# A change to a kernel

A Trainium2 kernel in raw Bass. Each change is traced through the code before it is run; then its result is given, and at the end why.

## The inputs

From the reference program:

~~~python
D_MODEL = 1024
BATCH = 1
SEQ = 512
DEPTH = 1
HEAD_DIM = 64
N_ATTN_HEADS = 8
N_HGRN_HEADS = 8
ATTN_WIDTH = N_ATTN_HEADS * HEAD_DIM
HGRN_WIDTH = N_HGRN_HEADS * HEAD_DIM
MIX_WIDTH = ATTN_WIDTH + HGRN_WIDTH
IN_PROJ_WIDTH = 3 * ATTN_WIDTH + 4 * HGRN_WIDTH
DILATED_CONFIGS = ((128, 1), (512, 4), (2048, 16))
ATTN_BLOCK = 128
HGRN_CHUNK = 32
N_GROUPS = 4
EXPERTS_PER_GROUP = 8
N_EXPERTS = N_GROUPS * EXPERTS_PER_GROUP
EXPERT_TOP_K = 2
D_EXPERT = 512
MOE_BLOCK = 128
EPS = 1e-6
DEPTH_2 = 2
GRID_W = 64
CTX_LEN = 256
N_EVEN = (DEPTH_2 + 1) // 2
N_ODD = DEPTH_2 // 2
D_FF = 4 * D_MODEL
N_MOD = 6
F32 = jnp.float32
MLA_HEADS = 8
MLA_NOPE = 64
MLA_ROPE = 32
MLA_V = 64
MLA_QK = MLA_NOPE + MLA_ROPE
MLA_Q_RANK = 3 * D_MODEL // 8
MLA_KV_RANK = D_MODEL // 4
ROPE_THETA = 10000.0
Q_BLOCK = 128
GLA_HEADS = 4
GLA_DK = 64
GLA_DV = 128
GLA_GATE_RANK = 16
GLA_GATE_NORM = 16.0
GLA_CHUNK = 64
GDN_HEADS = 8
GDN_DK = 64
GDN_DV = 128
GDN_CONV = 3
GDN_CHUNK = 64
def setup_inputs(seed=0):
    out = dict(first_inputs(seed))
    for name, value in second_inputs(seed + 1).items():
        if name != "x":
            out[name + "_2"] = value
    return out
def setup_inputs(seed=0):
    import zlib
    import numpy as np
    out = dict(_drawn_inputs(seed))
    spreads = {}
    factors = {'b_group': 4.838,
     'b_router': 4.939,
     'norm1_w_2': 2.678,
     'mla_q_norm_2': 8.0,
     'mla_w_uq_2': 3.189,
     'mla_kv_norm_2': 8.0,
     'gla_gate_bias_2': 8.0,
     'gla_o_norm_2': 7.632,
     'gdn_o_norm_2': 27.261,
     'norm2_w_2': 5.972}
    for name, (base, spread) in spreads.items():
        noise = np.random.default_rng([zlib.crc32(name.encode()), seed]).standard_normal(out[name].shape)
        drawn = base * np.exp(spread * noise) if base else spread * noise
        out[name] = jnp.asarray(drawn.astype(out[name].dtype))
    for name, factor in factors.items():
        out[name] = (out[name] * factor).astype(out[name].dtype)
    return out
~~~

## The kernel

This version passes the check below. Parts that the changes do not touch are left out, as marked.

~~~python
from contextlib import ExitStack
import numpy as np
import concourse.bass as bass
from concourse import mybir
class Parts:
    pass
P = 128
D = 1024
KT = D // P
S = 512
CTX = 256
TT = S + CTX
BANK = 512
EPS = 1e-6
HEADS = 8
FP = mybir.dt.float32
# ... lines 17 to 43 left out
    same = lambda n: (i[:, None] // n) == (i[None, :] // n)
# ... lines 45 to 50 left out
    mult = ((dist >= 0) & (dist <= 128)) * 1.0 + ((dist >= 0) & (dist % 4 == 0)) + ((dist >= 0) & (dist % 16 == 0))
# ... lines 52 to 58 left out
    cos, sin = np.ones((P, TT)), np.zeros((P, TT))
    rot = np.zeros((P, 32))
# ... lines 61 to 84 left out
def setup(nc, ctx, d):
    E = Parts()
    E.nc, E.d = nc, d
    E.ps = ctx.enter_context(nc.psum_tensor("ps", [P, 8 * BANK], FP))
    E.bank = lambda b, w=BANK, p=P: E.ps[0:p, b * BANK:b * BANK + w]
    E.hT = ctx.enter_context(nc.sbuf_tensor("hT", [P, KT, TT], FP))
    E.aT = ctx.enter_context(nc.sbuf_tensor("aT", [P, KT, TT], FP))
    E.vcol = ctx.enter_context(nc.sbuf_tensor("vcol", [P, 256], FP))
    E.base = ctx.enter_context(nc.sbuf_tensor("base", [P, 3 * P + 32], FP))
    E.ident, E.ones, E.blk64 = (E.base[:, i * P:(i + 1) * P] for i in range(3))
    E.fold = E.base[:, 3 * P:3 * P + 32]
    E.mod = ctx.enter_context(nc.sbuf_tensor("mod", [P, 2, 6 * KT, 2], FP))
    E.nw = ctx.enter_context(nc.sbuf_tensor("norm_weights", [P, 2, 2, KT, 2], FP))
    E.v = lambda name, i: E.vcol[:, VEC_AT[name] + i:VEC_AT[name] + i + 1]
    def sem(name):
        return nc.alloc_semaphore(name=name)
    E.sem = sem
    E.cst = lambda name: d["cst"][:, CST_AT[name][0]:CST_AT[name][0] + CST_AT[name][1]]
    return E
def opening(E, ring):
    nc, d, sem = E.nc, E.d, E.sem
    rows = (P, N_VEC - P)
    base_in, vec_in, ctx_in, x_in = sem("base_loaded"), sem("vec_loaded"), sem("ctx_loaded"), [sem(f"x_loaded{t}") for t in range(4)]
    vec_turned, x_turned, x_act, x_dve, ctx_turned, squared, rooted, diagonal = (sem(f"open_{x}") for x in (
        "vec_turned", "x_turned", "x_act", "x_dve", "ctx_turned", "squared", "rooted", "diagonal"))
    with ExitStack() as c:
        sb = lambda n, s: c.enter_context(nc.sbuf_tensor(n, s, FP))
        vrow, xr, cr, sq = sb("vec_rows", [P, 2, P]), sb("x_rows", [P, 4, D]), sb("ctx_rows", [P, 2, D]), sb("x_squares", [P, 4, D])
        total, rstd, diag = sb("x_total", [P, 4]), sb("x_rstd", [P, 4]), sb("x_diag", [P, 4, P])
# ... lines 114 to 176 left out
def ring_of(E, c, name, ws, slots=2, at_once=True, room=None, early=0):
# ... lines 178 to 181 left out
    G.loaded = [E.sem(f"{name}_w_loaded{i}") for i in range(slots)]
# ... lines 183 to 198 left out
        self.E, self.T = E, T
        self.squared, self.added = E.sem(f"{name}_squared"), E.sem(f"{name}_squares_added")
# ... lines 201 to 206 left out
    def square(self, act, n):
        if n >= 2:
            act.wait_ge(self.added, max(1, n - 2))
        act.activation(self.square_of(self.E, n, self.T), self.E.hT[:, n, 0:self.T], ACT.Square).then_inc(self.squared, 1)
# ... lines 211 to 220 left out
        sb = lambda n: c.enter_context(E.nc.sbuf_tensor(f"{name}_{n}", [P, KT, T], mybir.dt.float32r))
        self.E, self.T, self.scale, self.shift = E, T, scale, shift
        self.segs = [(0, S)] + ([(S, T)] if T > S else [])
        self.high, self.low = sb("x_high"), sb("x_low")
        self.summed, self.rooted, self.scaled, self.x_high, self.x_low = (E.sem(f"{name}_{x}") for x in (
            "summed", "rooted", "scaled", "x_high", "x_low"))
    def sums(self, pe):
        E = self.E
# ... lines 229 to 232 left out
    def root(self, act):
        E, rstd = self.E, Squares.sum_of(self.E, self.T)
        act.preload_act_table_set("natural_log_exp_and_others")
        act.wait_ge(self.summed, 1)
        act.activation(rstd, E.ps[:, 6 * BANK:6 * BANK + self.T], ACT.Ln, scale=1.0 / D, bias=EPS).then_inc(self.rooted, 1)
        act.wait_ge(self.rooted, 1)
        act.activation(rstd, rstd, ACT.Exp, scale=-0.5).then_inc(self.rooted, 1)
# ... lines 240 to 245 left out
        E, rstd, ns = self.E, Squares.sum_of(self.E, self.T), len(self.segs)
# ... lines 247 to 263 left out
    def root(self, act):
        pass
# ... lines 266 to 270 left out
        E = self.E
# ... lines 272 to 288 left out
        at = lambda k: E.aT[:, k, 0:S]
        self.sums_out, self.log, self.inverse, self.mean, self.root2 = at(5), at(6), at(4), at(3), at(2)
        self.both, self.ctx_root = at(7), E.aT[:, 7, S:TT]
    def sums(self, pe):
        E = self.E
        pe.wait_ge(self.copied, 1)
        for row, bank in ((0, 4), (64, 5)):
            last = pe.matmul(E.bank(bank), E.ones[row:row + 1, :], self.sums_out[row:row + 1, :], start=True, stop=True)
        last.then_inc(self.summed, 1)
    def root(self, act):
        E = self.E
        act.activation(self.sums_out, E.bank(6), ACT.Copy).then_inc(self.copied, 1)
        act.activation(self.ctx_root, E.bank(7, CTX), ACT.Ln, scale=1.0 / D, bias=EPS).then_inc(self.ctx_rooted, 1)
        act.wait_ge(self.ctx_rooted, 1)
        act.activation(self.ctx_root, self.ctx_root, ACT.Exp, scale=-0.5).then_inc(self.ctx_rooted, 1)
        act.wait_ge(self.summed, 1)
        act.activation(self.log, E.bank(4), ACT.Ln, scale=1.0 / D, bias=EPS).then_inc(self.logged, 1)
        act.wait_ge(self.logged, 1)
        act.activation(self.inverse, self.log, ACT.Exp, scale=-1.0).then_inc(self.squared_root, 1)
        act.activation(self.roots, self.log, ACT.Exp, scale=-0.5).then_inc(self.first_root, 1)
        act.wait_ge(self.ratio, 1)
        act.activation(self.root2, self.mean, ACT.Ln, scale=1.0 / D, bias=EPS).then_inc(self.second_log, 1)
        act.wait_ge(self.second_log, 1)
        act.activation(self.root2, self.root2, ACT.Exp, scale=-0.5).then_inc(self.second_root, 1)
# ... lines 313 to 317 left out
        E = self.E
# ... lines 319 to 321 left out
        E = self.E
# ... lines 323 to 337 left out
        E = self.E
# ... lines 339 to 356 left out
        E = self.E
# ... lines 358 to 366 left out
def gemm(E, name, jobs, banks=8, split=None, ahead=None, normed=None, squares=None, then_fetch=None, then=None, stream=None):
    nc, sem = E.nc, E.sem
    full = sem(f"{name}_bank_full")
    ends, at = [], 0
# ... lines 371 to 373 left out
    freed = {"act": sem(f"{name}_act_freed"), "dve": sem(f"{name}_dve_freed")}
    units = [(j, u) for j, job in enumerate(jobs) for u in job["units"]]
# ... lines 376 to 380 left out
    for u, (j, (_, _, _, part)) in enumerate(units):
# ... lines 382 to 390 left out
        slots, loaded = G.slots, G.loaded
# ... lines 392 to 565 left out
def kn(w):
    return w.rearrange("(k p) n -> p k n", p=P)
def feature_unit(E, x, n0, m, t0, t1, who, ev, kt=KT):
# ... lines 569 to 571 left out
def token_unit(E, x, t0, n, who, ev, kt=KT, pick=None):
# ... lines 573 to 580 left out
def act_copy(dst, func=ACT.Copy, scale=1.0):
# ... lines 582 to 584 left out
def norm(E, name, src, dst, kt, width, T, scale, shift=None, segs=None):
    nc, sem = E.nc, E.sem
    segs = segs or [(0, T)]
    parts = [(0, min(T, BANK))] + ([(BANK, T)] if T > BANK else [])
    squared, summed, rooted, scaled = (sem(f"{name}_{x}") for x in ("squared", "summed", "rooted", "scaled"))
    with nc.sbuf_tensor(f"{name}_sq", [P, 2, T], FP) as sq, nc.sbuf_tensor(f"{name}_rstd", [P, T], FP) as rstd, \
# ... lines 591 to 620 left out
def gated_norm(E, name, o, dst, tiles, T, width, summer, scale, gate, gate_T=None):
    nc, sem = E.nc, E.sem
    squared, summed, rooted, scaled = (sem(f"{name}_{x}") for x in ("squared", "summed", "rooted", "scaled"))
    per = -(-T // BANK)
    parts = [(0, min(T, BANK))] + ([(BANK, T)] if T > BANK else [])
    with nc.sbuf_tensor(f"{name}_sq", [P, 2, T], FP) as sq, nc.sbuf_tensor(f"{name}_rstd", [P, tiles, T], FP) as rstd, \
# ... lines 627 to 660 left out
    turned, act_out, dve_out = (E.sem(f"{name}_{x}") for x in ("turned", "act_out", "dve_out"))
# ... lines 662 to 688 left out
        nc, sem = E.nc, E.sem
        self.E = E
# ... lines 691 to 694 left out
        self.loaded = [sem(f"ada_w_loaded{i}") for i in range(2)]
# ... lines 696 to 725 left out
    def copy(self, act, layer):
        act.wait_ge(self.full, self.BATCH * (layer + 1))
        act.activation(self.rows[:], self.E.bank(7), ACT.Copy).then_inc(self.copied, 1)
# ... lines 729 to 734 left out
        E, b0 = self.E, VEC_AT["ada_b_2"] + 48 * layer
# ... lines 736 to 746 left out
    nc, d, sem = E.nc, E.d, E.sem
    hT, aT = E.hT, E.aT
    with ExitStack() as c:
        sb = lambda n, s: c.enter_context(nc.sbuf_tensor(n, s, FP))
        qkv = sb("a_qkv", [P, 12, S])
        qT, kT, V = (qkv[:, 4 * i:4 * i + 4] for i in range(3))
        H = Parts()
        H.q, later = sb("h_q", [P, 4, S]), sb("h_rest", [P, 2, KT * S])
        H.f, H.i, H.gate, H.key = (later[:, i // 2, 4 * S * (i % 2):4 * S * (i % 2 + 1)].rearrange("p (n t) -> p n t", n=4) for i in range(4))
# ... lines 756 to 802 left out
def resid_gemm(E, name, w, x, T, gate, squares=None, then_fetch=None, then=None, ahead=None):
    segs = [(0, S)] + ([(S, T)] if T > S else [])
# ... lines 805 to 811 left out
    gemm(E, name, [dict(w=kn(w[:, g * 512:(g + 1) * 512]),
                        units=[feature_unit(E, x, n * P, P, a, b, "dve", ev(4 * g + n, s, a, b))
                               for n in range(4) for s, (a, b) in enumerate(segs)]) for g in range(2)],
         split=(x, KT, T), squares=squares, then_fetch=then_fetch, then=then, ahead=ahead)
# ... lines 816 to 1139 left out
                def take(j):
                    act.wait_ge(out, j + 1)
                    act.activation(oT[:, j, :], E.bank(bank_o(j)), ACT.Copy).then_inc(taken, 1)
                    act.wait_ge(taken, j + 1)
                    if j >= 2:
                        act.wait_ge(summed, j - 1)
                    act.activation(sq[:, j % 2, :], oT[:, j, :], ACT.Square).then_inc(squared, 1)
                def root(j):
                    act.wait_ge(summed, j + 1)
                    if j >= 2:
                        act.wait_ge(scaled, j - 1)
                    act.activation(rstd[:, j % 2, :], E.bank(j % 2), ACT.Ln, scale=1.0 / 64, bias=EPS).then_inc(rooted, 1)
                    act.wait_ge(rooted, 2 * j + 1)
                    act.activation(rstd[:, j % 2, :], rstd[:, j % 2, :], ACT.Exp, scale=-0.5).then_inc(rooted, 1)
# ... lines 1154 to 1412 left out
def experts(E, R):
# ... lines 1414 to 1416 left out
    with ExitStack() as c:
# ... lines 1418 to 1432 left out
        with nc.Block() as block:
# ... lines 1434 to 1522 left out
            def _(act):
                n_pass = act.value_load(R.passes[0:1, 0:1], min_val=1, max_val=S // SLOTS)
                def take(par, step, bank=4):
                    act.activation(xg[:, par, 2 * step:2 * step + 2, :], E.bank(bank).rearrange("p (k n) -> p k n", k=2),
                                   ACT.Copy, scale=-1.0).then_inc(xg_out, 1)
# ... lines 1528 to 1625 left out
        last_in, last_out, squared, square_in = (sem(f"exp_last_{n}") for n in ("scattered", "added", "squared", "square_in"))
# ... lines 1627 to 1755 left out
def mlp(E, layer, T, W, end, ring, next_weights):
    nc, d, sem = E.nc, E.d, E.sem
    name = f"mlp{layer}"
    segs = [(0, S)] + ([(S, T)] if T > S else [])
    ns = len(segs)
    CW = D_FF // CHUNKS
    HT, ST, NT = CW // P, CW // MW, MW // P
    STEPS = 2 * ST * CHUNKS
    U = NT * ns
    unit = [(n, s, a, b) for n in range(NT) for s, (a, b) in enumerate(segs)]
# ... lines 1766 to 1883 left out
def even_mixer(E, ring, project):
# ... lines 1885 to 1887 left out
    segs = [(0, S), (S, TT)]
    with ExitStack() as c:
        sb = lambda n, s: c.enter_context(nc.sbuf_tensor(n, s, FP))
        early = ring.ring[:].rearrange("p s n -> p (s n)")
        cq, ckv = early[:, 0:3 * TT].rearrange("p (n t) -> p n t", n=3), early[:, 3 * TT:5 * TT].rearrange("p (n t) -> p n t", n=2)
        kpe = sb("kpe", [P, TT])
        gq, gk, gv, gg, glow = sb("gq", [P, 2, TT]), sb("gk", [P, 2, TT]), sb("gv", [P, 6, 512]), sb("gg", [P, 4, TT]), \
            sb("glow", [32, TT])
        X = Parts()
        X.gate_up, X.masks = sb("gla_gate_up", [32, 2, 256]), early[:, 5 * TT:5 * TT + 2 * P].rearrange("p (z n) -> p z n", z=2)
        X.loaded, X.count = sem("even_loaded"), 80
        gate_dram = nc.dram_tensor("gla_gate", [P, 4, TT], FP).ap()
        def fetch(sp):
            sp.dma_start(X.gate_up[:].rearrange("p z n -> p (z n)"), E.cst("sin")[0:32, 0:512]).then_inc(X.loaded, 16)
            sp.wait_ge(X.loaded, 16)
            for z in range(2):
                sp.dma_start(X.gate_up[16 * z:16 * z + 16, z, :], d["gla_gate_up_2"][0, z]).then_inc(X.loaded, 16)
            sp.dma_start(X.masks[:, 0, :], E.cst("fwd64")).then_inc(X.loaded, 16)
            sp.dma_start(X.masks[:, 1, :], E.cst("bwd64")).then_inc(X.loaded, 16)
# ... lines 1907 to 1916 left out
        def low_unit(a, b):
            def ev(eng, ps):
                eng.wait_ge(normed.latent_out, KT)
                eng.tensor_copy(kpe[64:96, a:b], ps[64:96, :])
                return eng.tensor_copy(glow[:, a:b], ps[0:32, :])
            return feature_unit(E, aT, 0, 96, a, b, "dve", ev)
        turns = [turned_unit(E, [gg[:, n, t * P:(t + 1) * P] for n in range(4)], (2, 3), "act" if t % 2 else "dve",
                             (act_copy if t % 2 else dve_copy)(gv[:, t, :])) for t in range(6)]
        gemm(E, "proj2", [
            dict(w=ws[0], units=feats(0, 3, cq)),
            dict(w=ws[1], units=feats(0, 2, ckv)),
            dict(w=ws[2], units=feats(0, 2, gg[:, 0:2])),
            dict(w=ws[3], units=feats(0, 2, gg[:, 2:4])),
            dict(w=ws[4], units=feats(0, 2, gq, scale=0.125)),
            dict(w=ws[5], units=feats(0, 2, gk) + turns),
        ] + [dict(w=ws[6 + h], units=feats(0, 2, gg[:, 2 * h:2 * h + 2], func=ACT.Silu)) for h in range(2)] + [
            dict(w=ws[8], second=(64, kn(w[:, 640:672])), width=96, units=[low_unit(a, b) for a, b in segs]),
# ... lines 1934 to 1942 stand in the diff
    units = [(j, i, h2, 0 if i < 4 else S) for j in range(4) for i in range(6) for h2 in range(2)]
    n = len(units)
    scored, maxed, exped, inverted, divided, turned, evac_a, evac_v, summed, latent_out, ctx_out = (sem(f"mla_{x}") for x in (
        "scored", "maxed", "exped", "inverted", "divided", "turned", "evac_act", "evac_dve", "summed", "latent_out", "ctx_out"))
    with ExitStack() as c:
        sb = lambda nm, s: c.enter_context(nc.sbuf_tensor(nm, s, FP))
# ... lines 1949 to 1952 left out
        with nc.Block() as block:
# ... lines 1954 to 1957 left out
            def _(pe):
                def scores(u):
# ... lines 1960 to 1966 left out
                    last.then_inc(scored, 1)
# ... lines 1968 to 1997 left out
            def _(act):
# ... lines 1999 to 2004 left out
                def take(u):
                    act.wait_ge(turned, u + 1)
                    if u >= 4:
                        act.wait_ge(summed, u // 2 - 1)
                    L = min(BANK, length(u))
                    act.activation(pT[:, u // 2 % 2, u % 2, 0:L], E.bank(4, L), ACT.Copy).then_inc(evac_a, 1)
# ... lines 2011 to 2026 left out
            def _(dve):
                def largest(u):
                    dve.wait_ge(scored, u + 1)
                    dve.tensor_reduce(neg[:, u:u + 1], score(u, length(u)), AX.X, ALU.max, negate=True).then_inc(maxed, 1)
# ... lines 2031 to 2033 left out
                def take(u):
                    dve.wait_ge(turned, u + 1)
                    if u >= 4:
                        dve.wait_ge(summed, u // 2 - 1)
                    if length(u) > BANK:
                        dve.tensor_copy(pT[:, u // 2 % 2, u % 2, BANK:TT], E.bank(5, TT - BANK)).then_inc(evac_v, 1)
                    else:
                        dve.sem_inc(evac_v, 1)
                for t in range(n + 3):
# ... lines 2043 to 2046 left out
                    if t >= 3:
                        take(t - 3)
# ... lines 2049 to 2053 left out
                    pool.tensor_tensor(p, p, inv[:, u:u + 1].to_broadcast([P, length(u)]), ALU.mult).then_inc(divided, 1)
GLA_C = 64
NCH = TT // GLA_C
# ... lines 2057 to 2063 stand in the diff
    pair_of = lambda i: (ORDER[i] // 2, ORDER[i] % 2)
    segs = [(0, S), (S, TT)]
    own = E.aT[:].rearrange("p k t -> p (k t)")
    St = own.rearrange("p (q s v) -> p q s v", q=4, v=P)
    sq, rstd = lambda n: E.aT[:, n, :], lambda n: E.aT[:, 5 + n, :]
    wide = lambda b: E.ps[:, b * BANK:b * BANK + TT]
    with ExitStack() as c:
# ... lines 2071 to 2077 stand in the diff
        reset = early[:, 0:TT]
        AT = lgB[:].rearrange("p a b t -> p (a b t)")[:, 0:16 * P].rearrange("p (u h i z t) -> p u h i z t", u=2, h=2, i=2, z=2)
        oT = gg
# ... lines 2081 to 2090 stand in the diff
        after_turn = lambda i: range(4 * i + 3, 4 * i + 4)
        pairs = [(j, g) for j in range(2) for g in range(3)]
        n = len(pairs)
        by_dve = lambda f: f >= NQ and (f - NQ) % 2 == 1
        acts_upto = lambda f: sum(not by_dve(x) for x in range(f + 1))
# ... lines 2096 to 2098 left out
        chunk_of = lambda z, step: (step + 8 if step < 4 else step - 4) if z == 0 else 11 - step
        place = lambda z, t: (t if z == 0 else 3 - t) if t < 4 else (t - 4 if z == 0 else 5 - t)
        with nc.Block() as block:
# ... lines 2102 to 2110 stand in the diff
                    if i >= 2:
                        pe.wait_ge(key_act, i - 1)
# ... lines 2113 to 2115 left out
                    for s, (t0, t1) in enumerate(segs):
                        last = pe.matmul(E.bank(b + s, t1 - t0), X.gate_up[:, z, j * P:(j + 1) * P], glow[:, t0:t1], start=True, stop=True)
                    last.then_inc(logit, 1)
                def sums(x, first, count, parts):
                    for k in range(count):
                        pe.wait_ge(squared, first + k + 1)
                        for bank, a, b in parts:
                            last = pe.matmul(E.bank(bank, b - a), E.ones, sq(first + k)[:, a:b], start=(k == 0), stop=(k == count - 1))
                    last.then_inc(summed, 1)
                def fillers(fs):
# ... lines 2126 to 2135 stand in the diff
                            if dves_upto(f - 3):
# ... lines 2137 to 2146 stand in the diff
                    pe.wait_ge(key_mul, i + 1)
                    pe.wait_ge(biased, min(4, i + 2))
# ... lines 2149 to 2151 left out
                def gain(i):
# ... lines 2153 to 2159 left out
                    else:
                        pe.wait_ge(states, i)
                    def part(r, t, at):
# ... lines 2163 to 2176 left out
                def scores(u):
                    j, g = pairs[u]
                    pe.wait_ge(in_mul, 4 * (j + 1))
                    if u >= 2:
                        pe.wait_ge(masked, 2 * (u - 1))
                    elif u == 1:
                        pe.wait_ge(unit_act, acts_upto(len(fill) - 1))
                        pe.wait_ge(unit_dve, dves_upto(len(fill) - 1))
                    for i in range(2):
                        t = 2 * g + i
                        for z in range(2):
                            for h2 in range(2):
                                lo, at = 64 * h2, (2 * i + z) * P
                                last = pe.matmul(E.bank(bank_s(u, h2))[:, at:at + P], ki[lo:lo + 64, 2 * z + j, t * P:(t + 1) * P],
                                                 qd[lo:lo + 64, 2 * z + j, t * P:(t + 1) * P], start=True, stop=True)
                    last.then_inc(scored, 1)
                def outputs(u):
                    j, g = pairs[u]
                    o = lambda h2: E.bank(bank_o(u, h2), 2 * P)
                    pe.wait_ge(masked, 2 * (u + 1))
                    pe.wait_ge(states, 2 * j + 2)
                    if u >= 2:
                        pe.wait_ge(taken, 2 * (u - 1))
                    else:
                        pe.wait_ge(states, 4)
# ... lines 2202 to 2216 left out
                pe.wait_ge(X.loaded, X.count)
                logits(0)
                logits(1)
                sums(cq, 0, 3, [(0, 0, S), (1, S, TT)])
                sums(ckv, 3, 2, [(2, 0, S), (7, S, TT)])
# ... lines 2222 to 2228 left out
                fillers(range(16, len(fill)))
                scores(0)
# ... lines 2231 to 2236 stand in the diff
                def bias(i):
                    act.wait_ge(logit, i + 1)
                    act.activation(lg(i), wide(3 + 2 * i if i < 2 else 3), ACT.Identity, bias=E.v("gla_gate_bias_2", ORDER[i])).then_inc(biased, 1)
                def softplus(i):
# ... lines 2241 to 2243 left out
                    act.activation(B(i), B(i), ACT.Ln, bias=1.0).then_inc(logged, 1)
                def copy_units(fs):
                    for f in fs:
                        if by_dve(f):
                            continue
# ... lines 2249 to 2255 stand in the diff
                for m in range(5):
                    act.activation(sq(m), cq[:, m, :] if m < 3 else ckv[:, m - 3, :], ACT.Square).then_inc(squared, 1)
                act.preload_act_table_set("natural_log_exp_and_others")
                bias(0)
                bias(1)
                act.wait_ge(summed, 1)
                act.activation(rstd(0), wide(0), ACT.Ln, scale=1.0 / 384, bias=EPS).then_inc(rooted, 1)
# ... lines 2263 to 2289 left out
                for u, (j, g) in enumerate(pairs):
                    act.wait_ge(out, u + 1)
                    for h2 in range(2):
                        act.activation(oT[:, 2 * j + h2, 2 * g * P:(2 * g + 2) * P], E.bank(bank_o(u, h2), 2 * P), ACT.Copy).then_inc(taken, 1)
            @block.vector
            def _(dve):
# ... lines 2296 to 2317 left out
                def scale(x, first, count, r, gain):
                    dve.wait_ge(rooted, 2 * r + 2)
                    for k in range(count):
                        dve.scalar_tensor_tensor(out=x[:, k, :], in0=x[:, k, :], scalar=E.v(gain, k), in1=rstd(r), op0=ALU.mult,
                                                 op1=ALU.mult).then_inc(scaled, 1)
                def copy_units(fs):
                    for f in fs:
                        if by_dve(f):
                            dve.wait_ge(unit, f + 1)
                            dve.tensor_copy(V[:, fill[f][1] // P, :], E.bank(f % 3)).then_inc(unit_dve, 1)
                def gained(i, step):
                    z, odd, p = pair_of(i)[0], step % 2, (step % 4 if step < 4 else step - 4) // 2
                    r = odd if z == 0 else 1 - odd
                    at = (7 * BANK + 256 * r if step < 4 else (5 + r) * BANK) + P * p
                    return E.ps[:, at:at + P]
                def state(i):
# ... lines 2334 to 2336 left out
                    dve.tensor_copy(St[:, q, 0, :], gained(i, 0)).then_inc(state_steps, 1)
                    for step in range(1, NCH - 1):
                        dve.wait_ge(state_steps, (NCH - 2) * i + step)
                        ch = chunk_of(z, step)
                        ins = dve.scalar_tensor_tensor(out=St[:, q, step, :], in0=St[:, q, step - 1, :], scalar=dec[:, q, ch:ch + 1],
                                                       in1=gained(i, step), op0=ALU.mult, op1=ALU.add)
                        ins.then_inc(state_steps, 1) if step < NCH - 2 else ins.then_inc(states, 1)
# ... lines 2344 to 2349 left out
                for i in range(4):
                    q, (z, j) = ORDER[i], pair_of(i)
                    dve.wait_ge(key_exp, i + 1)
                    dve.tensor_tensor(lg(i), lg(i), gk[:, j, :], ALU.mult).then_inc(key_mul, 1)
# ... lines 2354 to 2360 left out
                        negate(i + 2)
                    if i == 3:
# ... lines 2363 to 2368 stand in the diff
                        dve.wait_ge(out, u - 1)
                    for h2 in range(2):
# ... lines 2371 to 2403 stand in the diff
                def sums(k):
                    pe.wait_ge(squared, k + 1)
                    if k >= 2:
                        pe.wait_ge(logged, k - 1)
                    for a, b in segs:
# ... lines 2409 to 2501 stand in the diff
def odd_mixer(E, ring, conv_room, project):
    nc, d, sem = E.nc, E.d, E.sem
    w = d["gdn_w_in_2"][0]
    gate_dram = nc.dram_tensor("gdn_gate", [P, KT, S], FP).ap()
    with ExitStack() as c:
        sb = lambda n, s: c.enter_context(nc.sbuf_tensor(n, s, FP))
# ... lines 2508 to 2515 left out
        own = E.aT[:].rearrange("p k t -> p (k t)")
# ... lines 2517 to 2550 left out
class ChunkGates:
# ... lines 2552 to 2573 left out
    def logits(self, pe):
# ... lines 2575 to 2581 left out
        for i in range(2):
            for g in range(2):
                for z in range(2):
                    heads = self.rows[:, i, 8 * z + 4 * g:8 * z + 4 * g + 4].rearrange("o (j a) -> o a j", j=2)
# ... lines 2586 to 2619 left out
    def inputs(self, dve):
# ... lines 2621 to 2623 left out
        for z in range(2):
            ins = dve.tensor_tensor(self.x.rearrange("p s (z n) -> p s z n", z=2)[:, :, z], self.raw[:, :, z, 0, :],
# ... lines 2626 to 2650 left out
def short_conv(E, w, q, k, vc, xh, xl, ring, own, gates, constants):
# ... lines 2652 to 2654 left out
    items = [(piece(q[:, p, :]), S, 64.0) for p in range(4)] + [(k[:, :, p % 2, p // 2, :], TT, 1.0) for p in range(4)]
    sq, rstd = ([own[:, at + TT * i:at + TT * i + TT] for i in range(2)] for at in (3072, 3072 + 2 * TT))
    squared, summed, rooted, used, turned, keys_out = (sem(f"l2_{x}") for x in ("squared", "summed", "rooted", "used", "turned", "keys_out"))
    loaded, ring = ring.loaded, ring.ring[:].rearrange("p s (k n) -> p s k n", k=KT)
    with ExitStack() as c:
# ... lines 2660 to 2666 left out
        with nc.Block() as block:
# ... lines 2668 to 2711 left out
            def _(act):
                def square(e):
                    x_, T, _ = items[e]
                    if e >= 2:
                        act.wait_ge(summed, e - 1)
                    act.activation(piece(sq[e % 2][:, 0:T]), x_, ACT.Square).then_inc(squared, 1)
                def root(e):
                    _, T, scale = items[e]
                    act.preload_act_table_set("natural_log_exp_and_others")
                    act.wait_ge(summed, e + 1)
                    if e >= 2:
                        act.wait_ge(used, e - 1)
                    act.activation(rstd[e % 2][:, 0:T], E.ps[:, 6 * BANK:6 * BANK + T], ACT.Ln, scale=scale, bias=scale * EPS).then_inc(rooted, 1)
                    act.wait_ge(rooted, 2 * e + 1)
                    act.activation(rstd[e % 2][:, 0:T], rstd[e % 2][:, 0:T], ACT.Exp, scale=-0.5).then_inc(rooted, 1)
# ... lines 2727 to 2824 left out
def delta(E, G, O, room, more, gate_dram, project, constants):
    nc, d, sem = E.nc, E.d, E.sem
    with ExitStack() as c:
# ... lines 2828 to 2834 left out
        for p in range(2):
            b = {}
            for i, n in enumerate(names):
                at = 6 * p + i
# ... lines 2839 to 2862 left out
        uu, ws, vna, vnv, ds, st, sg, oo, oadd, gate_in, os_, squared, rooted, normed_p, normed_v, turned = (sem(f"delta_{n}") for n in (
# ... lines 2864 to 2875 left out
        def norm_by(eng, s, c_):
            at = 8 * (s - 8) + 4 * c_
# ... lines 2878 to 3087 left out
                def take(u, l):
                    b = B[u % 2]
                    after(act, m, u, l, 5)
                    after(act, t, u, l, 5)
                    act.activation(both(b["M"]), region(u, 0), ACT.Copy).then_inc(mc[u % 2], 1)
                    act.activation(both(b["T"]), region(u, 1), ACT.Copy).then_inc(tc[u % 2], 1)
# ... lines 3094 to 3293 left out
                def key(u, dst, by, who):
                    for z in range(2):
                        last = tt_(zja(B[u % 2][dst])[:, z], G.kt[:, chunk_at(z, u)],
                                   by[:, u, 4 * z:4 * z + 4].rearrange("p (a j) -> p j a", a=2).unsqueeze(3).to_broadcast([P, 2, 2, 64]))
                    last.then_inc(who[u % 2], 1)
# ... lines 3299 to 3412 left out
~~~

## The check

Each version is built for the chip and then run in the instruction-level simulator with its race detector on. The run must end, and the outputs must be finite and agree with the reference within bounds. A version can fail by a data race, a semaphore race, a deadlock, NaN or inf, wrong values, a read of memory that it has not written, or a refusal by the build. The simulator fills memory that was never written with NaN and refuses most reads of bytes that still belong to an earlier tile.

## Change 1, to the kernel above

~~~diff
--- before.py
+++ after.py
@@ -1934,9 +1934,9 @@
         ], ahead=ring, normed=normed, then_fetch=fetch)
         ahead.close()
         qh, V, X.ukv = sb("mla_q", [P, HEADS, TT]), sb("mla_v", [P, 6, 512]), sb("mla_ukv", [P, 2, HEADS * P])
-        gla_and_queries(E, X, cq, ckv, gq, gk, gv, gg, glow, qh, V, gate_dram)
+        gla_and_queries(E, X, cq, ckv, kpe, gq, gk, gv, gg, glow, qh, V, gate_dram)
         kh = sb("mla_k", [P, HEADS, TT])
-        keys_and_gates(E, X, ckv, kpe, qh, kh, gg, gate_dram)
+        keys_and_gates(E, X, ckv, kpe, kh, gg, gate_dram)
         mla_units(E, qh, kh, V, project)
 def mla_units(E, qh, kh, V, project):
     nc, sem = E.nc, E.sem
@@ -2057,7 +2057,7 @@
 QK = 96
 def step_of(z, ch):
     return (ch + 4 if ch < 8 else ch - 8) if z == 0 else 11 - ch
-def gla_and_queries(E, X, cq, ckv, gq, gk, gv, gg, glow, qh, V, gate_dram):
+def gla_and_queries(E, X, cq, ckv, kpe, gq, gk, gv, gg, glow, qh, V, gate_dram):
     nc, d, sem = E.nc, E.d, E.sem
     C = GLA_C
     ORDER = (0, 2, 1, 3)
@@ -2071,7 +2071,10 @@
         sb = lambda n, s: c.enter_context(nc.sbuf_tensor(n, s, FP))
         dec = sb("gla_dec", [P, 4, NCH])
         lgB, qd, ki = sb("gla_lgB", [P, 2, 2, TT]), sb("gla_qd", [P, 4, TT]), sb("gla_ki", [P, 4, TT])
-        uq = sb("mla_uq", [P, 3, HEADS * QK])
+        uq, trig, rot = sb("mla_uq", [P, 3, HEADS * P]), sb("trig", [P, S]), sb("rot", [P, 32])
+        part = lgB[:].rearrange("p a b t -> p (a b t)")[:, 16 * P:16 * P + 2 * S].rearrange("p (i t) -> p i t", i=2)
+        heads = uq[:].rearrange("p k (h x) -> p (k h) x", x=P)
+        ropes = [kpe[64:96, 0:S]] + [qh[64:96, h, 0:S] for h in range(HEADS)]
         lg, B = (lambda i: lgB[:, 0, i % 2, :]), (lambda i: lgB[:, 1, i % 2, :])
         chunks = lambda t: t.rearrange("p (c t) -> p c t", t=C)
         early = V[:].rearrange("p t n -> p (t n)")
@@ -2081,10 +2084,11 @@
         keys = gg[:].rearrange("p q t -> p (q t)").rearrange("p (i n) -> p i n", n=512)
         (reset_in, w_in, stored, squared, summed, rooted, scaled, logit, biased, negated, exped, logged, sigmoid, cum, ends, expo, key_exp, dec_exp,
          in_exp, key_mul, in_mul, key_turned, key_act, key_dve, half_gains, gains, state_steps, states, unit, unit_act, unit_dve,
-         scored, masked, out, taken, rest) = (sem(f"gla_{n}") for n in (
+         scored, masked, out, taken, rest, uq_in, rotated, trig_in, swapped, with_sin, with_cos, roped) = (sem(f"gla_{n}") for n in (
              "reset_in", "w_in", "gates_stored", "squared", "summed", "rooted", "scaled", "logit", "biased", "negated", "exped", "logged", "sigmoid", "cum", "ends",
              "expo", "key_exp", "dec_exp", "in_exp", "key_mul", "in_mul", "key_turned", "key_act", "key_dve", "half_gains", "gains",
-             "state_steps", "states", "unit", "unit_act", "unit_dve", "scored", "masked", "out", "taken", "rest"))
+             "state_steps", "states", "unit", "unit_act", "unit_dve", "scored", "masked", "out", "taken", "rest",
+             "uq_in", "uq_rotated", "trig_in", "kpe_swapped", "with_sin", "with_cos", "roped"))
         fill = [(h, a, b) for h in range(HEADS) for a, b in segs] + [(None, t * P, t * P + P) for t in range(6)]
         NQ = 2 * HEADS
         before_turn = lambda i: range(4 * i, 4 * i + 3)
@@ -2102,9 +2106,17 @@
             @block.sync
             def _(sp):
                 sp.dma_start(reset, E.cst("reset64")).then_inc(reset_in, 16)
-                sp.dma_start(uq[:], kn(d["mla_w_uq_2"][0])).then_inc(w_in, 16)
+                for k in range(3):
+                    sp.dma_start(uq[:, k, :].rearrange("p (h x) -> p h x", x=P)[:, :, 0:QK],
+                                 d["mla_w_uq_2"][0][k * P:(k + 1) * P, :].rearrange("p (h x) -> p h x", x=QK)).then_inc(uq_in, 16)
                 sp.dma_start(gate_dram, gg[:]).then_inc(stored, 16)
-                sp.dma_start(X.ukv[:], kn(d["mla_w_ukv_2"][0])).then_inc(w_in, 16)
+                for k in range(2):
+                    for part_ in range(2):
+                        sp.dma_start(X.ukv[:, k, 512 * part_:512 * part_ + 512].rearrange("p (h x) -> p h x", x=64),
+                                     d["mla_w_ukv_2"][0][k * P:(k + 1) * P, :].rearrange("p (h x) -> p h x", x=P)[:, :, 64 * part_:64 * part_ + 64]).then_inc(w_in, 16)
+                sp.dma_start(trig[64:96, :], E.cst("cos")[64:96, 0:S]).then_inc(trig_in, 16)
+                sp.dma_start(trig[96:128, :], E.cst("sin")[64:96, 0:S]).then_inc(trig_in, 16)
+                sp.dma_start(rot[64:96, :], E.cst("rot")[64:96, :]).then_inc(trig_in, 16)
             @block.tensor
             def _(pe):
                 def logits(i):
@@ -2126,10 +2138,12 @@
                     for f in fs:
                         h, a, b = fill[f]
                         if f == 0:
-                            pe.wait_ge(w_in, 32)
+                            pe.wait_ge(uq_in, 48)
+                            pe.wait_ge(rotated, 2)
                             pe.wait_ge(scaled, 3)
                             pe.wait_ge(rooted, 4)
                         if f == NQ:
+                            pe.wait_ge(w_in, 64)
                             pe.wait_ge(scaled, 5)
                         if f >= 3:
                             pe.wait_ge(unit_act, acts_upto(f - 3))
@@ -2137,10 +2151,10 @@
                                 pe.wait_ge(unit_dve, dves_upto(f - 3))
                         if h is not None:
                             for k in range(3):
-                                last = pe.matmul(E.bank(f % 3, b - a, QK), uq[:, k, QK * h:QK * (h + 1)], cq[:, k, a:b], start=(k == 0), stop=(k == 2))
+                                last = pe.matmul(E.bank(f % 3, b - a), uq[:, k, P * h:P * (h + 1)], cq[:, k, a:b], start=(k == 0), stop=(k == 2))
                         else:
                             for k in range(2):
-                                last = pe.matmul(E.bank(f % 3), ckv[:, k, a:b], X.ukv[:, k, :].rearrange("p (h x) -> p h x", x=P)[:, :, 64:128],
+                                last = pe.matmul(E.bank(f % 3), ckv[:, k, a:b], X.ukv[:, k, 512:1024],
                                                  start=(k == 0), stop=(k == 1))
                         last.then_inc(unit, 1)
                 def turn_keys(i):
@@ -2231,6 +2245,11 @@
                 for u in range(n):
                     if u + 1 < n:
                         scores(u + 1)
+                    if u == 0:
+                        pe.wait_ge(trig_in, 48)
+                        pe.matmul(E.ps[96:128, 2 * BANK:3 * BANK], rot[64:96, :], kpe[64:96, 0:S], start=True, stop=True).then_inc(swapped, 1)
+                    if u == 1:
+                        pe.wait_ge(with_sin, 1)
                     outputs(u)
             @block.scalar
             def _(act):
@@ -2249,7 +2268,7 @@
                         h, a, b = fill[f]
                         act.wait_ge(unit, f + 1)
                         if h is not None:
-                            ins = act.activation(qh[0:QK, h, a:b], E.bank(f % 3, b - a, QK), ACT.Copy, scale=QK ** -0.5)
+                            ins = act.activation(qh[:, h, a:b], E.bank(f % 3, b - a), ACT.Copy, scale=QK ** -0.5)
                         else:
                             ins = act.activation(V[:, a // P, :], E.bank(f % 3), ACT.Copy)
                         ins.then_inc(unit_act, 1)
@@ -2363,6 +2382,20 @@
                         copy_units(range(16, 18))
                     state(i)
                 copy_units(range(18, len(fill)))
+                def sines(i):
+                    if i >= 2:
+                        dve.wait_ge(roped, i - 1)
+                    if i == 0:
+                        dve.wait_ge(swapped, 1)
+                        dve.wait_ge(trig_in, 48)
+                        dve.tensor_tensor(part[64:96, 0, :], E.ps[96:128, 2 * BANK:3 * BANK], trig[96:128, :], ALU.mult).then_inc(with_sin, 1)
+                    else:
+                        dve.wait_ge(unit_act, acts_upto(2 * (i - 1)))
+                        dve.tensor_tensor(part[64:96, i % 2, :], qh[96:128, i - 1, 0:S], trig[96:128, :], ALU.mult).then_inc(with_sin, 1)
+                def rope(i):
+                    dve.wait_ge(with_sin, i + 1)
+                    dve.wait_ge(with_cos, i + 1)
+                    dve.tensor_tensor(ropes[i], ropes[i], part[64:96, i % 2, :], ALU.add).then_inc(roped, 1)
                 for u in range(n):
                     dve.wait_ge(scored, u + 1)
                     if u >= 2:
@@ -2371,33 +2404,55 @@
                         dve.tensor_tensor(AT[:, u % 2, h2].rearrange("p i z t -> p i (z t)"),
                                           X.masks[:].rearrange("p z t -> p (z t)").unsqueeze(1).to_broadcast([P, 2, 2 * P]),
                                           E.bank(bank_s(u, h2)).rearrange("p (i n) -> p i n", i=2), ALU.mult).then_inc(masked, 1)
+                    if u == 0:
+                        sines(0)
+                    elif u < n - 1:
+                        if u == 1:
+                            rope(0)
+                        for i in (2 * u - 1, 2 * u):
+                            sines(i)
+                        for i in (2 * u - 1, 2 * u):
+                            rope(i)
             @block.gpsimd
             def _(pool):
+                pool.wait_ge(uq_in, 48)
+                part_of = lambda at: heads[:, :, at:at + 32].rearrange("p m (a f) -> p m a f", a=2)
+                pool.tensor_scalar(part_of(96)[:, :, :, 0:8], part_of(64)[:, :, :, 8:16], -1.0, None, ALU.mult).then_inc(rotated, 1)
+                pool.tensor_copy(part_of(96)[:, :, :, 8:16], part_of(64)[:, :, :, 0:8]).then_inc(rotated, 1)
                 for i in range(4):
                     q, j = ORDER[i], pair_of(i)[1]
                     pool.wait_ge(in_exp, 2 * i + 1)
                     pool.tensor_tensor(ki[:, q, :], ki[:, q, :], gk[:, j, :], ALU.mult).then_inc(in_mul, 1)
                     pool.wait_ge(in_exp, 2 * i + 2)
                     pool.tensor_tensor(qd[:, q, :], qd[:, q, :], gq[:, j, :], ALU.mult).then_inc(in_mul, 1)
-def keys_and_gates(E, X, ckv, kpe, qh, kh, oT, gate_dram):
-    nc, d, sem = E.nc, E.d, E.sem
+                pool.wait_ge(trig_in, 48)
+                pool.wait_ge(swapped, 1)
+                pool.wait_ge(in_mul, 8)
+                for i, x in enumerate(ropes):
+                    if i:
+                        pool.wait_ge(with_cos, i)
+                        pool.wait_ge(unit_act, acts_upto(2 * (i - 1)))
+                    pool.tensor_tensor(x, x, trig[64:96, :], ALU.mult).then_inc(with_cos, 1)
+def keys_and_gates(E, X, ckv, kpe, kh, oT, gate_dram):
+    nc, sem = E.nc, E.sem
     segs = [(0, S), (S, TT)]
     sq, rstd, dst = (lambda k: E.aT[:, 6 + k % 2, :]), (lambda k: E.aT[:, k, :]), (lambda k: E.aT[:, 4 + k, :])
     wide = lambda k: E.ps[:, 2 * (k % 2) * BANK:2 * (k % 2) * BANK + TT]
-    units = [(h, a, b) for h in range(HEADS) for a, b in segs]
+    units = [(hp, a, b) for hp in range(HEADS // 2) for a, b in segs]
+    by_act = lambda u: u % 2 == 1
     with ExitStack() as c:
-        sb = lambda n, s: c.enter_context(nc.sbuf_tensor(n, s, FP))
-        cos, sin, rot, part = sb("cos", [P, S]), sb("sin", [P, S]), sb("rot", [P, 32]), sb("rope_part", [P, 2, S])
-        gg = sb("gla_gate_back", [P, 4, TT])
-        gated, gate_in, loaded, squared, summed, logged, rooted, scaled, unit, unit_out, swapped, partner, owned, done = (sem(f"kag_{n}") for n in (
-            "gated", "gate_in", "loaded", "squared", "summed", "logged", "rooted", "scaled", "unit", "unit_out", "swapped", "partner", "own", "done"))
-        items = [kpe[64:96, 0:S]] + [qh[64:96, h, 0:S] for h in range(HEADS)]
+        gg = c.enter_context(nc.sbuf_tensor("gla_gate_back", [P, 4, TT], FP))
+        gate_in, squared, summed, logged, rooted, scaled, unit, out_act, out_dve = (sem(f"kag_{n}") for n in (
+            "gate_in", "squared", "summed", "logged", "rooted", "scaled", "unit", "out_act", "out_dve"))
+        def take(eng, u, copy, freed):
+            hp, a, b = units[u]
+            eng.wait_ge(unit, u + 1)
+            for h2 in range(2):
+                last = copy(kh[0:64, 2 * hp + h2, a:b], E.ps[64 * h2:64 * h2 + 64, (4 + u % 4) * BANK:(4 + u % 4) * BANK + b - a])
+            last.then_inc(freed, 1)
         with nc.Block() as block:
             @block.sync
             def _(sp):
-                sp.dma_start(cos[64:96, :], E.cst("cos")[64:96, 0:S]).then_inc(loaded, 16)
-                sp.dma_start(sin[64:96, :], E.cst("sin")[64:96, 0:S]).then_inc(loaded, 16)
-                sp.dma_start(rot[64:96, :], E.cst("rot")[64:96, :]).then_inc(loaded, 16)
                 sp.dma_start(gg[:], gate_dram).then_inc(gate_in, 16)
             @block.tensor
             def _(pe):
@@ -2409,93 +2464,71 @@
                         last = pe.matmul(wide(k)[:, a:b], E.ones, sq(k)[:, a:b], start=True, stop=True)
                     last.then_inc(summed, 1)
                 def key(u):
-                    h, a, b = units[u]
-                    if u >= 3:
-                        pe.wait_ge(unit_out, u - 2)
+                    hp, a, b = units[u]
+                    if u >= 4:
+                        pe.wait_ge(out_act if by_act(u) else out_dve, (u - 4) // 2 + 1)
                     for k in range(2):
-                        last = pe.matmul(E.bank(4 + u % 3, b - a, 64), X.ukv[:, k, P * h:P * h + 64], ckv[:, k, a:b], start=(k == 0), stop=(k == 1))
+                        last = pe.matmul(E.bank(4 + u % 4, b - a), X.ukv[:, k, P * hp:P * hp + P], ckv[:, k, a:b], start=(k == 0), stop=(k == 1))
                     last.then_inc(unit, 1)
-                def swap(i):
-                    if i == 0:
-                        pe.wait_ge(loaded, 48)
-                    else:
-                        pe.wait_ge(partner, i)
-                    pe.matmul(E.ps[64:96, 7 * BANK:8 * BANK], rot[64:96, :], items[i], start=True, stop=True).then_inc(swapped, 1)
-                for u in range(2):
-                    key(u)
+                key(0)
                 sums(0)
+                key(1)
                 sums(1)
-                for u in range(2, 6):
+                for u in range(2, 4):
                     key(u)
                 sums(2)
+                key(4)
                 sums(3)
-                swap(0)
-                for u in range(6, 16):
+                for u in range(5, 8):
                     key(u)
-                    if u - 5 < len(items):
-                        swap(u - 5)
             @block.scalar
             def _(act):
-                for k in range(4):
+                copy = lambda out, ps: act.activation(out, ps, ACT.Copy)
+                def square(k):
                     if k >= 2:
                         act.wait_ge(summed, k - 1)
                     act.activation(sq(k), oT[:, k, :], ACT.Square).then_inc(squared, 1)
-                    if k >= 1:
-                        act.wait_ge(summed, k)
-                        act.activation(rstd(k - 1), wide(k - 1), ACT.Ln, scale=1.0 / P, bias=EPS).then_inc(logged, 1)
-                act.wait_ge(summed, 4)
-                act.activation(rstd(3), wide(3), ACT.Ln, scale=1.0 / P, bias=EPS).then_inc(logged, 1)
-                for k in range(4):
+                def log(k):
+                    act.wait_ge(summed, k + 1)
+                    act.activation(rstd(k), wide(k), ACT.Ln, scale=1.0 / P, bias=EPS).then_inc(logged, 1)
+                def root(k):
                     act.wait_ge(logged, k + 1)
                     act.activation(rstd(k), rstd(k), ACT.Exp, scale=-0.5).then_inc(rooted, 1)
-                act.wait_ge(done, 1)
-                for h in range(HEADS):
+                def rope_rows(h):
                     act.activation(kh[64:96, h, :], kpe[64:96, :], ACT.Copy)
+                square(0)
+                square(1)
+                rope_rows(0)
+                log(0)
+                square(2)
+                root(0)
+                take(act, 1, copy, out_act)
+                log(1)
+                square(3)
+                root(1)
+                for k in (2, 3):
+                    rope_rows(k - 1)
+                    log(k)
+                    root(k)
+                    take(act, 2 * k - 1, copy, out_act)
+                for h in range(3, HEADS):
+                    rope_rows(h)
+                take(act, 7, copy, out_act)
             @block.vector
             def _(dve):
-                def key(u):
-                    h, a, b = units[u]
-                    dve.wait_ge(unit, u + 1)
-                    dve.tensor_copy(kh[0:64, h, a:b], E.bank(4 + u % 3, b - a, 64)).then_inc(unit_out, 1)
-                def turned(i):
-                    dve.wait_ge(swapped, i + 1)
-                    if i >= 2:
-                        dve.wait_ge(done, i - 1)
-                    dve.tensor_tensor(part[64:96, i % 2, :], sin[64:96, :], E.ps[64:96, 7 * BANK:8 * BANK], ALU.mult).then_inc(partner, 1)
-                    dve.wait_ge(owned, i + 1)
-                    dve.wait_ge(partner, i + 1)
-                    dve.tensor_tensor(items[i], items[i], part[64:96, i % 2, :], ALU.add).then_inc(done, 1)
                 def scale(k):
                     dve.wait_ge(rooted, k + 1)
                     dve.scalar_tensor_tensor(out=dst(k), in0=oT[:, k, :], scalar=E.v("gla_o_norm_2", 0), in1=rstd(k), op0=ALU.mult,
                                              op1=ALU.mult).then_inc(scaled, 1)
-                dve.wait_ge(loaded, 48)
-                for u in range(6):
-                    key(u)
-                turned(0)
                 for k in range(4):
-                    key(6 + k)
+                    take(dve, 2 * k, dve.tensor_copy, out_dve)
                     scale(k)
-                    turned(k + 1)
-                for u in range(10, 16):
-                    key(u)
-                    if u - 5 < len(items):
-                        turned(u - 5)
             @block.gpsimd
             def _(pool):
-                pool.wait_ge(loaded, 48)
-                for i, x in enumerate(items):
-                    pool.wait_ge(swapped, i + 1)
-                    if i >= 2:
-                        pool.wait_ge(gated, min(4, i - 1))
-                    pool.tensor_tensor(x, x, cos[64:96, :], ALU.mult).then_inc(owned, 1)
-                    if 1 <= i <= 4:
-                        k = i - 1
-                        if k == 0:
-                            pool.wait_ge(gate_in, 16)
-                        pool.wait_ge(scaled, k + 1)
-                        pool.wait_ge(owned, i + 1)
-                        pool.tensor_tensor(dst(k), dst(k), gg[:, k, :], ALU.mult).then_inc(gated, 1)
+                pool.wait_ge(gate_in, 16)
+                for k in range(4):
+                    pool.wait_ge(scaled, k + 1)
+                    pool.tensor_tensor(dst(k), dst(k), gg[:, k, :], ALU.mult)
 def odd_weights(E):
     w = E.d["gdn_w_in_2"][0]
     return [kn(w[:, a:a + 256]) for a in range(2048, 3072, 256)] + [kn(w[:, 3072:3104])]
~~~

### Trace

**1. Hunks.**
- a. `even_mixer`: `kpe` is passed to `gla_and_queries`, and `qh` leaves `keys_and_gates`.
- b. Allocation: `uq` widens to [P,3,1024]; `trig`, `rot` are new; `part` is columns 2048..3071 of flat `lgB`; `heads`, `ropes` are views.
- c. New semaphores `uq_in`, `rotated`, `trig_in`, `swapped`, `with_sin`, `with_cos`, `roped`.
- d. SP: 3 DMAs for `uq`, 4 for `X.ukv` (K halves at 0:512, V halves at 512:1024), 3 for `trig`/`rot`.
- e. `fillers`: new waits; query matmuls write 128 partitions; V reads `ukv[:, k, 512:1024]`.
- f. PE loop: swap matmul into bank 2, partitions 96:128.
- g. ACT copies 128 partitions of `qh`.
- h. DVE `sines`, `rope`; POOL rotates `uq` and multiplies by cos.
- i. `keys_and_gates`: 8 pair units in banks 4..7, copies split between ACT and DVE, rope removed.

**2. SBUF growth.** `uq` grows from 3·768·4 = 9216 to 12288 B, `trig` adds 2048 B, `rot` 128 B: 5248 B in all. Some of the other allocations are left out, so the total cannot be formed.

**3. DMA counts.** `uq_in` reaches 3·16 = 48, `w_in` 4·16 = 64, `trig_in` 3·16 = 48. Every wait is for the full count. Is all of `uq` written? The DMAs fill columns 0:96 of each head. The two POOL instructions fill `part_of(96)` halves 0:8 and 8:16 for a = 0, 1, which is 96:128. They read 64:96 after `uq_in` 48 and write disjoint bytes. PE waits `rotated` 2 at f = 0.

**4. The name `part`.** The PE function defines its own nested `def part(r, t, at)` inside `gain`, a local name. The DVE closures see the outer view, so nothing is shadowed there.

**5. Is `part` free when `sines(0)` writes it?** Flat `lgB` is lg(0) 0:768, lg(1) 768:1536, B(0) 1536:2304, B(1) 2304:3072. `part` overlaps both B tiles, and `AT` (0:2048) overlaps B(0) too. `sines(0)` follows `dve.wait_ge(scored, 1)`. `scores(0)` has j = 0 and waits `in_mul` 4 only. `sines(0)` also waits `swapped` 1, issued after `scores(1)`, also j = 0. It follows `state(3)` on DVE, which follows `dve.wait_ge(key_exp, 4)`. The last readers of B(2), B(3) (the `in_exp` activations) are in lines left out. This stays open as a possible race.

**6. Bank 2 for the swap.** Fillers use bank `f % 3`; with 22 fills, f = 20 last uses bank 2. `scores(1)` waits `unit_act` and `unit_dve` for all fills, and the swap is issued after it on PE. The writer side closes there. `pe.wait_ge(with_sin, 1)` before `outputs(1)` protects the DVE read. `bank_s` and `bank_o` are left out, so whether `outputs(0)` or `scores` touch bank 2 cannot be decided. The output starts at partition 96 and the operands at 64; the Trainium skill, "TensorE: Matmul & The Clock Gate", allows tile positions at 0/32/64/96.

**7. Operand partitions in `sines`.** For i = 0, in0 is PSUM 96:128 and the single SBUF input is `trig[96:128]`. For i ≥ 1, `qh[96:128]` and `trig[96:128]` both start at 96. `rope` reads `ropes[i]` and `part` at 64. POOL reads `x` and `trig[64:96]` at 64. Two SBUF inputs never start in different quadrants.

**8. Rope chain by hand, n = 6.**
- u = 0: `sines(0)` gives `with_sin` 1.
- u = 1: `rope(0)` waits sin 1, cos 1, gives `roped` 1. `sines(1)` writes slot 1. `sines(2)` writes slot 0 after `roped` 1. Then `rope(1)`, `rope(2)` bring `roped` to 3.
- u = 2: `sines(3)` waits `roped` 2 (slot 1, read by `rope(1)`); `sines(4)` waits 3.
- u = 4: i = 7, 8 cover the last of nine `ropes`.

`unit_act` at `acts_upto(2*(i-1))` is the copy of head i−1, segment (0,S): fill index 2h. POOL writes `kpe[64:96]` only after `swapped` 1, so the matmul has read it. POOL writes `qh` rows 64:96 while DVE reads rows 96:128, which are disjoint.

**9. A cycle?** POOL's cos work needs `in_mul` 8 (its own), which needs `in_exp` 8, and `swapped`, which needs `scores(1)` and `trig_in`. `scores(2)` waits `masked` 2, given at u = 0 before `sines(0)`. `outputs(1)` waits `masked` 4, given at u = 1 before `rope(0)`, and `with_sin` 1, given earlier. `scores(3)` already waited `in_mul` 8. DVE blocks only on POOL, which does not wait on `out` or `masked`. No cycle forms.

**10. Do query values agree?** Row 96+j of head h is the weight column ∓(64 + partner) applied to `cq`: first eight of each sixteen take −(second eight), and the second take the first. The scale `QK ** -0.5` is applied to all 128 rows. `rot`'s definition is left out, so the sign cannot be compared.

**11. `keys_and_gates`, banks.** Units use banks 4 + u % 4; `wide(k)` uses 0–1 and 2–3. Unit u ≥ 4 reuses the bank of u−4, same parity, same engine. u = 4 waits `out_dve` 1 (take 0); u = 5 `out_act` 1 (take 1); u = 6 `out_dve` 2; u = 7 `out_act` 2 (take 3). `X.ukv[:, k, P*hp : P*hp+P]` holds K of heads 2hp, 2hp+1 in the new layout. The increment sits on the second copy only; the PSUM page of the Trainium skill describes these queues as strict FIFO, which covers the first copy's read reasonably.

**12. Progress there.** PE: key0, sums0, key1, sums1, key2, key3, sums2 (`squared` 3, `logged` 1), key4 (`out_dve` 1), sums3 (`logged` 2), key5–7. ACT gives `logged` 1 and `squared` 3 from `summed` 1; take 1 needs `unit` 2. Take 5 needs `unit` 6, from key5, needing `out_act` 1. DVE take 6 needs `unit` 7, needing `out_dve` 2. All can be met.

**13. Aliases in `aT`.** `sq(k)` is aT[6 + k%2], `dst(k)` is aT[4+k], so `dst(2)` = `sq(0)`/`sq(2)` and `dst(3)` = `sq(3)`. `scale(2)` waits `rooted` 3, which follows `logged` 3, which follows `summed` 3: sums(2) has read aT[6]. `scale(3)` likewise follows `summed` 4. Both close.

**14. Removed waits.** `act.wait_ge(done, 1)` guarded `kpe`; the rope now finishes in the previous block. The old `gated` waits ordered POOL against itself; the four gate multiplies touch disjoint `dst(k)`, each after `scaled` k+1. `kh` rows 64:96 and 0:64 are disjoint.

**15. POOL neighbours.** The rotation pair precedes `ki`/`qd` multiplies on other buffers. Each cos multiply waits `with_cos` i, the first `in_mul` 8.

**16. Weighing.** No fault follows from the printed lines. Open risks, in order: SBUF space after 5248 B of growth, the first write of `part` over B tiles, and bank 2 against unseen bank maps. The riskiest new access that can be checked is the swap into bank 2, closed by the `unit_act`/`unit_dve` waits in `scores(1)` and `pe.wait_ge(with_sin, 1)`. The forecast is a pass.

Verdict before the run: it passes the check (chance of passing: 62 in 100).

### Result

The version passed the check. It also gave the right result on a Trainium2 chip.

## Why change 1 passed

A near version failed with a data race:

~~~text
RaceCondition: Serialization hazard (Pool instruction with Q7 core 4 reading SBUF partitions 64-79 then Pool instruction with Q7 core 0 reading SBUF partitions 64-79): the earlier instruction is Pool instruction #101 and engine Pool is only synchronized with Pool instructions through #97 when the current instruction issues; two Q7 cores both reading, or both writing, the same 16 SBUF partitions at the same time can corrupt data and hang the Pool engine (seen on trn2 hardware). Make the Pool engine wait for the earlier instruction's completion before it issues the current one.
Earlier instruction:
[cut]
~~~

From that version to this one:

~~~diff
--- before.py
+++ after.py
@@ -2428,6 +2428,8 @@
                 pool.wait_ge(trig_in, 48)
                 pool.wait_ge(swapped, 1)
+                pool.wait_ge(in_mul, 8)
                 for i, x in enumerate(ropes):
                     if i:
+                        pool.wait_ge(with_cos, i)
                         pool.wait_ge(unit_act, acts_upto(2 * (i - 1)))
                     pool.tensor_tensor(x, x, trig[64:96, :], ALU.mult).then_inc(with_cos, 1)
~~~

The weakest place was the new cos loop on the Pool engine. Its multiplies use partitions 64:96 (`x`, `trig[64:96, :]`) and directly follow the `ki`/`qd` multiplies, which cover all 128 partitions.

The Trainium skill, "GPSIMD Engine Reference", states that consecutive Pool instructions are no barrier between Q7 cores. The deciding rule comes from the message: two Q7 cores reading, or writing, the same 16 partitions at once is a hazard, even without shared bytes.

In the near version nothing made Pool wait for its last `in_mul` multiplies. The pair is likely one of those (core 4) and the first cos multiply on `kpe[64:96, 0:S]` (core 0); the message's instruction text is cut. On trn2 this has been seen to corrupt data and hang the engine, as the message says; this kernel (the near version) was not run on a chip.

`pool.wait_ge(in_mul, 8)` waits for all 4·2 = 8 multiplies. `pool.wait_ge(with_cos, i)` makes each cos multiply wait for the one before it. Whether that second wait is needed on its own is not run. The kernel before the change had no 128-partition multiply before its first two cos multiplies in the same block; from i = 2 each cos multiply came after `pool.wait_ge(gated, min(4, i - 1))`, and each 128-partition gate multiply came after `pool.wait_ge(owned, i + 1)`.

The trace in hindsight. Step 15 decided it: it quoted `in_mul` 8 and `with_cos` i, the lines the near version lacked, but did not state the Q7-core rule. Step 16 named the bank 2 swap as riskiest instead.

Step 14 is true about the `gated` waits but incomplete: the removed `owned` wait also ordered Pool against itself and went unlisted. Step 9 is false in "DVE blocks only on POOL": the DVE loop also waits for `scored`, `out` and `swapped` from PE, `unit_act` from ACT and `trig_in` from the DMAs; its conclusion that no cycle forms held.

Steps 2, 5, 6 and 10 rested on left-out lines. The pass settles them for the check: SBUF space, `part` over the B tiles, bank 2 and the rotation sign. The chip run gave the right result, which does not exclude a rare race.

To carry over. When a change adds GPSIMD instructions on a partial partition range next to full-width ones, check that each waits on the previous Pool instruction's completion semaphore, even where the buffers differ.
